# A change to a kernel

A Trainium2 kernel in raw Bass. Each change is traced through the code before it is run; then its result is given, and at the end why.

## The inputs

From the reference program:

~~~python
D_MODEL = 2048
BATCH = 1
SEQ = 256
DEPTH = 1
N_META = 16
CHUNK = 128
Q_BLOCK = 128
RET_HEADS = 8
RET_QK_DIM = 128
RET_V_DIM = 128
MLA_HEADS = 8
MLA_NOPE = 128
MLA_ROPE = 64
MLA_V = 128
MLA_Q_RANK = 512
MLA_KV_RANK = 256
D_MIX = RET_HEADS * RET_V_DIM + MLA_HEADS * MLA_V
IN_SIZES = (RET_HEADS * RET_QK_DIM, RET_HEADS * RET_QK_DIM, RET_HEADS * RET_V_DIM,
            RET_HEADS * RET_V_DIM, MLA_Q_RANK, MLA_KV_RANK, MLA_ROPE)
D_IN = sum(IN_SIZES)
D_FF = 5632
ROPE_THETA = 10000.0
EPS = 1e-6
kernel_name = "hymba_retnet_mla_macaron_sandwich"
_drawn_inputs = setup_inputs
def setup_inputs(seed: int = 0) -> dict:
    key = jax.random.key(seed)
    ks = jax.random.split(key, 24)
    L = DEPTH
    return {
        "x": jax.random.normal(ks[0], (BATCH, SEQ, D_MODEL), jnp.float32),
        "meta_tokens": jax.random.normal(ks[1], (N_META, D_MODEL), jnp.float32),
        "ffn1_pre_norm": _gain(ks[2], (L, D_MODEL)),
        "ffn1_w_gate": _normal(ks[3], (L, D_MODEL, D_FF), D_MODEL),
        "ffn1_w_up": _normal(ks[4], (L, D_MODEL, D_FF), D_MODEL),
        "ffn1_w_down": _normal(ks[5], (L, D_FF, D_MODEL), D_FF),
        "ffn1_post_norm": _gain(ks[6], (L, D_MODEL)),
        "mix_pre_norm": _gain(ks[7], (L, D_MODEL)),
        "w_in": _normal(ks[8], (L, D_MODEL, D_IN), D_MODEL),
        "ret_group_norm": _gain(ks[9], (L, RET_HEADS * RET_V_DIM)),
        "mla_q_norm": _gain(ks[10], (L, MLA_Q_RANK)),
        "mla_w_uq": _normal(ks[11], (L, MLA_Q_RANK, MLA_HEADS * (MLA_NOPE + MLA_ROPE)), MLA_Q_RANK),
        "mla_kv_norm": _gain(ks[12], (L, MLA_KV_RANK)),
        "mla_w_uk": _normal(ks[13], (L, MLA_KV_RANK, MLA_HEADS * MLA_NOPE), MLA_KV_RANK),
        "mla_w_uv": _normal(ks[14], (L, MLA_KV_RANK, MLA_HEADS * MLA_V), MLA_KV_RANK),
        "w_out": _normal(ks[15], (L, D_MIX, D_MODEL), D_MIX),
        "mix_post_norm": _gain(ks[16], (L, D_MODEL)),
        "ffn2_pre_norm": _gain(ks[17], (L, D_MODEL)),
        "ffn2_w_gate": _normal(ks[18], (L, D_MODEL, D_FF), D_MODEL),
        "ffn2_w_up": _normal(ks[19], (L, D_MODEL, D_FF), D_MODEL),
        "ffn2_w_down": _normal(ks[20], (L, D_FF, D_MODEL), D_FF),
        "ffn2_post_norm": _gain(ks[21], (L, D_MODEL)),
    }
def setup_inputs(seed=0):
    import zlib
    import numpy as np
    out = dict(_drawn_inputs(seed))
    spreads = {}
    factors = {'ffn1_pre_norm': 2.695,
     'ffn1_post_norm': 3.858,
     'ret_group_norm': 33.688,
     'mla_q_norm': 8.0,
     'mla_kv_norm': 8.0,
     'mix_post_norm': 11.242,
     'ffn2_pre_norm': 18.984,
     'ffn2_post_norm': 33.92}
    for name, (base, spread) in spreads.items():
        noise = np.random.default_rng([zlib.crc32(name.encode()), seed]).standard_normal(out[name].shape)
        drawn = base * np.exp(spread * noise) if base else spread * noise
        out[name] = __import__('jax').numpy.asarray(drawn.astype(out[name].dtype))
    for name, factor in factors.items():
        out[name] = (out[name] * factor).astype(out[name].dtype)
    return out
~~~

## The kernel

This version passes the check below. Parts that the changes do not touch are left out, as marked.

~~~python
from contextlib import ExitStack
import numpy as np
import concourse.bass as bass
from concourse import mybir
ACT = mybir.ActivationFunctionType
ALU = mybir.AluOpType
AX = mybir.AxisListType
F32 = mybir.dt.float32
F32R = mybir.dt.float32r
P = 128
DM, FF = 2048, 5632
REAL, META = 256, 16
TOK = REAL + META
KC = DM // P
HEADS, DH, ROPE = 8, 128, 64
Q_RANK, KV_RANK = 512, 256
QC, CC = Q_RANK // P, KV_RANK // P
EPS = 1e-6
MLA_SCALE = float(DH + ROPE) ** -0.5
PAIRS = HEADS // 2
# ... lines 21 to 24 left out
FFN_UNITS = 12 * SEGS
# ... lines 26 to 28 left out
U_FFN = (0, FFN_UNITS + PRE_UNITS + PAIRS * (PAIR_UNITS + OUT_UNITS))
U_PRE = FFN_UNITS
U_MIX = U_PRE + PRE_UNITS
U_ALL = U_FFN[1] + FFN_UNITS
C_RQ, C_RK, C_RV, C_RG = 0, 1024, 2048, 3072
C_CQ, C_CKV, C_KR = 4096, 4608, 4864
A_FFN = (0, 4 + 4 * SEGS + 4 + 4 * PAIRS)
A_MIX = 4 + 4 * SEGS
# ... lines 37 to 43 stand in the diff
GAINS = G_KV + CC
def pair_unit(p, j):
    if isinstance(p, int):
        return U_MIX + (j if p == 0 else PAIR_UNITS + 15 * (p - 1) + j)
    raise TypeError("give loops their own base")
def constants():
    pos = np.concatenate([META + np.arange(REAL), np.arange(META)]).astype(np.float32)
# ... lines 51 to 57 left out
    mask = np.zeros((2, P, TOK))
    mask[0, :, 0:P], mask[0, :, P:REAL] = tri, -1e30
    mask[1, :, P:REAL] = tri
    log_g = np.log(1.0 - 2.0 ** (-5.0 - np.arange(HEADS)))
# ... lines 62 to 65 left out
    dm = np.exp((META + n[None, :] - np.arange(META)[:, None])[None] * log_g[:, None, None]) * DH ** -0.5
    f = lambda a: np.ascontiguousarray(a, dtype=np.float32)
    return {
        "rope_ret": f(rope(DH)), "rope_mla": f(rope(ROPE)), "mask": f(mask),
        "decay": f(d.reshape(PAIRS, 2, P, 3 * P).transpose(0, 2, 1, 3)),
        "decay_meta": f(dm.reshape(PAIRS, 2, META, REAL).transpose(0, 2, 1, 3)),
        "ident": f(np.eye(P)),
    }
def build(nc, a, out):
    ctx = ExitStack()
    with ctx:
        def sb(name, shape, dt=F32):
            return ctx.enter_context(nc.sbuf_tensor(name, shape, dt))
        def sem(name):
            return ctx.enter_context(nc.semaphore(name))
# ... lines 81 to 89 left out
        tmp = sb("tmp", [P, 4, TOK])
        gains = sb("gains", [P, GAINS])
        ident = sb("ident_sb", [P, P])
        ones = sb("ones", [P, P])
        rope_ret = sb("rope_ret_sb", [P, 2, TOK])
        rope_mla = sb("rope_mla_sb", [P, 2, TOK])
        mask = sb("mask_sb", [P, 2, TOK])
        ssq = sb("ssq", [P, TOK])
# ... lines 98 to 104 stand in the diff
        cq_lo = sb("cq_lo", [P, QC, REAL], F32R)
        h = hT[:, :].rearrange("p (c n) -> p c n", c=KC)
        acc_t = acc[:, :].rearrange("p (c n) -> p c n", c=KC)
        sil, act = tmp[:, 0:2, :], tmp[:, 2:4, :]
        swap, prod, probs = tmp[:, 0, :], tmp[:, 1, :], tmp[:, 2:4, :]
# ... lines 110 to 123 left out
        MIX = TOK + 3 * REAL + 2 * 640 + 2 * 3 * P + 2 * REAL + 2 * TOK + QC * REAL
# ... lines 125 to 131 left out
        keep = carve(mix, 2 * TOK + QC * REAL, 2 * TOK + QC * REAL)[:, 0, :]
# ... lines 133 to 138 left out
        x_sb = acc[:, 0:2 * DM].rearrange("p (t d) -> p t d", t=2)
        meta_sb = mix[0:META, 0:DM]
        gain_rows = mix[0:GAINS, DM:DM + P]
        bank = [ctx.enter_context(nc.psum_tensor(f"bank{i}", [P, 512], F32)) for i in range(8)]
        spill = nc.dram_tensor("h_spill", (P, KC * TOK), F32).ap()
        gains_in = sem("gains_in")
        consts_in = sem("consts_in")
        tables_in = sem("tables_in")
# ... lines 147 to 150 left out
        unit_used = sem("unit_used")
        ones_set = sem("ones_set")
        gains_tr = sem("gains_tr")
# ... lines 154 to 159 stand in the diff
        squared = sem("squared")
        pool_step = sem("pool_step")
# ... lines 162 to 168 stand in the diff
        up_scaled = sem("up_scaled")
        gate_scaled = sem("gate_scaled")
        silu_done = sem("silu_done")
# ... lines 172 to 223 left out
        def split_parts(u0, kind):
            if kind == "kr":
                src = slot(raw, u0, k=KC, n=KC * ROPE)
                hi, lo = (slot(r, u0, k=KC).rearrange("p k (r n) -> p k r n", r=2) for r in (w_hi, w_lo))
                return [(src, hi[:, :, r, :], lo[:, :, r, :]) for r in range(2)]
            if kind == "uq":
                src = slot(raw, u0, k=QC, n=QC * 384).rearrange("p k (h n) -> p k h n", h=2)
                hi, lo = (slot(r, u0, k=QC, n=QC * 384) for r in (w_hi, w_lo))
                cut = [(slice(0, DH), slice(0, 2 * DH)), (slice(DH, DH + ROPE), slice(2 * DH, 384))]
                return [(src[:, :, :, a_], *(x[:, :, b_].rearrange("p k (h n) -> p k h n", h=2) for x in (hi, lo)))
                        for a_, b_ in cut]
            n = CC * 256 if kind == "ukv" else UNIT
            return [tuple(x[:, u0 % SLOTS, 0:n] for x in (raw, w_hi, w_lo))]
        def pair_kind(j):
            return {8: "uq", 9: "ukv", 10: "ukv"}.get(j, "full")
        kt = {name: a[name].rearrange("(k p) n -> p k n", p=P) for name in
# ... lines 240 to 245 stand in the diff
            def load(u, u0, halves):
                if not (isinstance(u, int) and u < SLOTS):
                    sp.wait_ge(lo_ready, u - SLOTS + 1)
                for d, s in halves:
                    sp.dma_start(d, s).then_inc(raw_full[u0 % SLOTS], 16)
            def gate_up(u, u0, w, col, kh):
                v = slot(raw, u0, k=8)
                load(u, u0, [(v[:, 4 * i:4 * i + 4, :],
                              kt[w][:, 8 * kh + 4 * i:8 * kh + 4 * i + 4, bass.ds(col, 256)])
                             for i in range(2)])
            def down(u, u0, w, k0, k1, q):
                v = slot(raw, u0, k=4)
                load(u, u0, [(v[:, 2 * i:2 * i + 2, :], kt[w][:, bass.ds(k, 2), q * 512:q * 512 + 512])
                             for i, k in enumerate((k0, k1))])
            def ffn_loads(f, between=None):
                g, up, dn = (f"ffn{f + 1}_w_{x}" for x in ("gate", "up", "down"))
                U = U_FFN[f]
# ... lines 263 to 269 stand in the diff
                with sp.Fori(0, SEGS - 1) as i:
                    u0 = U + 8
                    u = sp.snap(i * 12 + u0)
                    col0 = sp.snap(i * SEG + SEG)
                    col1 = sp.snap(i * SEG + SEG + 256)
                    k0 = sp.snap(i * 4)
                    k1 = sp.snap(i * 4 + 2)
                    half(u, u0, col0)
                    for q in range(4):
                        down(u + 4 + q, u0 + 4 + q, dn, k0, k1, q)
                    half(u + 8, u0 + 8, col1)
                for q in range(4):
                    u = U + FFN_UNITS - 4 + q
                    down(u, u, dn, 4 * SEGS - 4, 4 * SEGS - 2, q)
            def pair_loads(u, u0, c256, c384, p2):
                for b, c in enumerate((C_RK, C_RQ, C_RV, C_RG)):
                    for kh in range(2):
                        gate_up(u + 2 * b + kh, u0 + 2 * b + kh, "w_in", c256[c], kh)
                v = slot(raw, u0 + 8, k=QC, n=QC * 384)
# ... lines 289 to 291 left out
                for j, w in enumerate(("mla_w_uk", "mla_w_uv")):
                    v = slot(raw, u0 + 9 + j, k=CC, n=CC * 256)
# ... lines 294 to 296 left out
                if not isinstance(p2, int):
                    sp.wait_ge(ret_masked, p2)
            sp.dma_start(meta_sb, a["meta_tokens"]).then_inc(x_in[0], 16)
            def x_loads(pieces):
# ... lines 301 to 308 stand in the diff
            v = slot(raw, u, k=KC, n=KC * ROPE)
            load(u, u, [(v[:, 8 * i:8 * i + 8, :], kt["w_in"][:, 8 * i:8 * i + 8, C_KR:C_KR + ROPE])
                        for i in range(2)])
            for b in range(2):
                for kh in range(2):
                    u = U_PRE + 3 + 2 * b + kh
                    gate_up(u, u, "w_in", C_CQ + 256 * b, kh)
            sp.wait_ge(h_ready, 2 * KC)
            sp.dma_start(spill, hT[:, :]).then_inc(spilled, 16)
            def decay_load(src_p):
                sp.dma_start(decay, a["decay"][src_p]).then_inc(decay_in, 16)
                sp.dma_start(decay_meta[0:META], a["decay_meta"][src_p]).then_inc(decay_in, 16)
            cols = {c: c for c in (0, C_RK, C_RV, C_RG)}
            pair_loads(U_MIX, U_MIX, cols, 0, 0)
            sp.wait_ge(lat_normed, 2)
            decay_load(0)
            with sp.Fori(0, PAIRS - 1) as i:
                u0 = U_MIX + PAIR_UNITS
                u = sp.snap(i * 15 + u0)
                cols = {c: sp.snap(i * 256 + (256 + c)) for c in (0, C_RK, C_RV, C_RG)}
                c384 = sp.snap(i * 384 + 384)
                p2 = sp.snap(i * 2 + 2)
                k0 = sp.snap(i * 2)
                k1 = sp.snap(i * 2 + HEADS)
                d0 = sp.snap(i * (P * 6 * P) + P * 6 * P)
                dm0 = sp.snap(i * (META * 2 * REAL) + META * 2 * REAL)
                pair_loads(u, u0, cols, c384, p2)
                dsrc = a["decay"].rearrange("a p h n -> (a p h n)")[bass.ds(d0, P * 6 * P)]
                sp.dma_start(decay, dsrc.rearrange("(p h n) -> p h n", p=P, h=2)).then_inc(decay_in, 16)
                msrc = a["decay_meta"].rearrange("a p h n -> (a p h n)")[bass.ds(dm0, META * 2 * REAL)]
                sp.dma_start(decay_meta[0:META], msrc.rearrange("(p h n) -> p h n", p=META, h=2)).then_inc(decay_in, 16)
# ... lines 340 to 344 left out
            sp.wait_ge(spilled, 16)
            sp.wait_ge(mix_ready, 4 * PAIRS)
            sp.dma_start(hT[:, :], spill).then_inc(reloaded, 16)
            ffn_loads(1)
            for b in range(4):
                for t in range(2):
                    sp.wait_ge(out_ready, 2 * b + t + 1)
                    sp.dma_start(out[t * P:(t + 1) * P, b * 512:(b + 1) * 512],
                                 raw[:, t, b * 512:(b + 1) * 512]).then_inc(stored, 16)
            sp.wait_ge(stored, 16 * 8)
        @block.gpsimd
        def _(pool):
            steps = [0]
            nc.gpsimd.memset(ones[:, :], 1.0).then_inc(ones_set, 1)
            nc.gpsimd.memset(eps, EPS).then_inc(ones_set, 1)
            nc.gpsimd.memset(ckv_hi[:, :, TOK:].bitcast(F32), 0.0).then_inc(pad_zero, 1)
            nc.gpsimd.memset(ckv_lo[:, :, TOK:].bitcast(F32), 0.0).then_inc(pad_zero, 1)
            def accumulate(src, c, last):
                if c == 0:
                    return
                n = src(c).shape[-1]
                so_far = src(0) if c == 1 else ssq[:, 0:n]
                if c > 1:
                    pool.wait_ge(pool_step, steps[0])
                add = nc.gpsimd.tensor_tensor(ssq[:, 0:n], so_far, src(c), ALU.add)
                if c == last:
                    add.then_inc(ssq_ready, 1)
                else:
                    add.then_inc(pool_step, 1)
                    steps[0] += 1
            def sum_output(norm, sq0, n):
                pool.wait_ge(ms_done, norm)
                for c in range(12):
                    pool.wait_ge(squared, sq0 + c + 1)
                    accumulate(lambda k: tmp[:, k % 4, 0:n], c, 11)
            def sum_residual(norm, sq0, n):
                if norm:
                    pool.wait_ge(ms_done, norm)
                for c in range(KC):
                    pool.wait_ge(squared, sq0 + c + 1)
# ... lines 385 to 390 stand in the diff
            sum_output(1, 16, TOK)
            add_to_residual(0, TOK)
            sum_residual(2, 32, TOK)
# ... lines 394 to 400 left out
        def _(act_e):
            def copy(o, i):
                return nc.scalar.activation(o, i, ACT.Copy)
            def split(u, u0, kind="full", filled=0):
                act_e.wait_ge(raw_full[u0 % SLOTS], filled + FILL * (u0 // SLOTS + 1))
                if not (isinstance(u, int) and u < SLOTS):
                    act_e.wait_ge(unit_used, u - SLOTS + 1)
                for src, hi, _ in split_parts(u0, kind):
                    last = copy(hi, src)
# ... lines 410 to 417 stand in the diff
                nc.scalar.activation(hn_hi[:, c, 0:n], h[:, c, 0:n], ACT.Copy, scale=gains[:, g:g + 1]).then_inc(hn_hi_done, 1)
            def square_residual(c, n):
                nc.scalar.activation(acc_t[:, c, 0:n], h[:, c, 0:n], ACT.Square).then_inc(squared, 1)
            def residual_operand(stage, n):
                for c in range(KC):
                    operand_hi(stage, c, n)
                    square_residual(c, n)
            def square_output(stage, q, n):
                for i in range(4):
                    c = 4 * q + i
                    if q < 3 or i == 3:
                        act_e.wait_ge(acc_ready, A_DONE[stage] + q + 1)
                    else:
                        act_e.wait_ge(tile_added, 3 * stage + i + 1)
                    if c == KC - 1:
                        act_e.wait_ge(ssq_ready, 2 * stage + 2)
                    elif q > 0:
                        act_e.wait_ge(pool_step, POOL_OUT[stage] + max(c - 4, 1))
                    nc.scalar.activation(tmp[:, i, 0:n], acc_t[:, c, 0:n], ACT.Square).then_inc(squared, 1)
            def ffn(f, n, tail):
                U = U_FFN[f]
# ... lines 439 to 447 left out
                for j in range(2 - f, 8):
                    split(U + j + 2, U + j + 2)
# ... lines 450 to 457 left out
                with act_e.Fori(0, SEGS - 1) as i:
                    u0 = U + 8
# ... lines 460 to 462 left out
                    for j in range(12):
                        split(u + (j + 2), u0 + j + 2, filled=filled)
# ... lines 465 to 471 left out
                        if j == 11:
                            act_hi(c0 + 2, 1)
# ... lines 474 to 479 stand in the diff
                        square_output(stage, q - 1, n)
                square_output(stage, 3, n)
                if stage < 2:
                    tail(u + 4)
            def swap_halves(index, src, n, width):
# ... lines 485 to 487 left out
                for b in range(P // width):
                    o = b ^ 1
                    last = copy(swap[b * width:(b + 1) * width, 0:n], src[o * width:(o + 1) * width, 0:n])
                last.then_inc(swapped, 1)
            def pair_projections(j, u, r0, h0, first):
# ... lines 493 to 508 left out
                if j == 9:
                    for c in range(2):
                        copy(mla_k[:, c, :], bank[(3, 0)[c]][:, 0:TOK]).then_inc(mk_ready, 1)
                    for c in range(2):
# ... lines 513 to 515 left out
                        copy(ret_v[0:META, c, REAL:], b[0:META, REAL:3 * P]).then_inc(v_ready, 1)
            def attention(j, h0, m0):
# ... lines 518 to 522 left out
                if j == 2:
                    exps(h0)
                    for c in range(2):
                        act_e.wait_ge(ret_ms, h0 + c + 1)
                        nc.scalar.activation(ret_rs[:, c, :], bank[4 + 2 * c][:, 0:REAL], ACT.Sqrt, bias=eps, scale=1.0 / DH).then_inc(ret_std, 1)
# ... lines 528 to 539 left out
            def exps(hd):
                for t in range(2):
                    act_e.wait_ge(neg_max, hd * 2 + (t + 1))
                    nc.scalar.activation(probs[:, t, :], probs[:, t, :], ACT.Exp, bias=small[:, 4 + t:5 + t],
                                         accum_out=small[:, 6 + t:7 + t]).then_inc(exp_done, 1)
            def probs_copy(hd):
                act_e.wait_ge(probs_tr, hd + 1)
                copy(sc[:, 0, 0:3 * P], bank[5][:, 0:3 * P])
                copy(sc[0:META, 0, 3 * P:640], bank[7][0:META, 0:REAL]).then_inc(probsT_ready, 1)
            def mix_hi_ret(h0, m0, c):
                act_e.wait_ge(ret_f, h0 + c + 1)
                copy(dn_hi[:, c, 0:REAL], ret_o[:, c, :]).then_inc(mix_hi_done, 1)
            def mix_hi_mla(hd, c):
# ... lines 553 to 568 stand in the diff
                if c == 0:
                    act_e.wait_ge(gains_ready, 1)
                operand_hi(0, c, TOK)
            split(3, 3)
# ... lines 573 to 576 left out
            def tail1(u):
                split(u + 2, u + 2, kind="kr" if u + 2 == U_PRE + 2 else "full")
# ... lines 579 to 585 left out
            def latent_std(index, rank, n):
                act_e.wait_ge(lat_ms, index + 1)
                nc.scalar.activation(rstd[:, 0:n], bank[7][:, 0:n], ACT.Sqrt, bias=eps, scale=1.0 / rank).then_inc(lat_std, 1)
            def latent_hi(before, tiles, n, f, dst):
                for c in range(tiles):
                    act_e.wait_ge(lat_normed, before + c + 1)
                    copy(dst[:, c, 0:n], f[:, c, 0:n]).then_inc(lat_hi_done, 1)
            for j in range(1, PRE_UNITS):
                u = U_PRE + j
# ... lines 595 to 634 left out
            def tail2(u):
                if u + 2 <= last:
                    split(u + 2, u + 2)
# ... lines 638 to 644 left out
        def _(pe):
            mm = nc.tensor.matmul
            def mm3(o, w, wl, x, xl, first, last):
                mm(o, w, x, start=first, stop=False)
                mm(o, w, xl, start=False, stop=False)
                return mm(o, wl, x, start=False, stop=last)
            def first_unit(u, u0, kh, banks, n, fine, after=None):
# ... lines 652 to 654 left out
                for k in range(8):
                    kk = 8 * kh + k
                    pe.wait_ge(hn_ready, fine + kk + 1)
                    for c in range(2):
                        cs = slice(c * P, (c + 1) * P)
                        last = mm3(bank[banks[c]][:, 0:n], wh[:, k, cs], wl[:, k, cs],
                                   hn_hi[:, kk, 0:n], hn_lo[:, kk, 0:n], kk == 0, kk == KC - 1)
                    if k == 7:
# ... lines 663 to 673 stand in the diff
                        last = mm3(bank[banks[c]][:, 0:n], wh[:, k, cs], wl[:, k, cs],
                                   hn_hi[:, kk, 0:n], hn_lo[:, kk, 0:n], kk == 0, kk == KC - 1)
                last.then_inc(unit_used, 1)
            def down_unit(u, u0, q, n, tiles=False, second=None):
# ... lines 678 to 684 left out
                for i, ks in parts:
# ... lines 686 to 690 left out
                        cs = slice(i * P, (i + 1) * P)
                        last = mm3(o, wh[:, k, cs], wl[:, k, cs], dn_hi[:, k, 0:n], dn_lo[:, k, 0:n],
                                   k == 0, k == 3)
# ... lines 694 to 707 stand in the diff
                A = A_FFN[f] + 4
                for j in range(8):
                    banks = ((0, 1), (2, 3), (4, 5), (6, 7))[j // 2]
                    if j < 2:
                        first_unit(U + j, U + j, j, banks, n, 2 * KC * f, after if f == 0 else None)
                        continue
                    if j == 2 and f == 0:
                        pe.wait_ge(gains_in, 16 * 8)
                        pe.wait_ge(h_ready, KC)
                        nc.tensor.transpose(bank[7][:, 0:GAINS], gain_rows, ident[0:GAINS, 0:GAINS]).then_inc(gains_tr, 1)
                    if j == 5:
                        if f == 0:
# ... lines 720 to 727 stand in the diff
                    c0 = pe.snap(i * 4 + (ch + 4))
                    a0 = pe.snap(i * 4 + A)
                    for j in range(4):
# ... lines 731 to 735 left out
                        proj_unit(u + j, u0 + j, j % 2, ((0, 1), (2, 3))[j // 2], n)
# ... lines 737 to 748 left out
                    for j in range(4):
                        if j == 0:
                            pe.wait_ge(acc_ready, a0 + 3)
                        proj_unit(u + (8 + j), u0 + 8 + j, j % 2, ((4, 5), (6, 7))[j // 2], n)
# ... lines 753 to 760 left out
            def pair_projections(j, u, u0, r0, h0, p0):
# ... lines 762 to 769 left out
                if j == 8:
                    pe.wait_ge(lo_ready, u + 9)
                    pe.wait_ge(vT_ready, h0 + 2)
                    pe.wait_ge(lat_ready, CC + QC)
# ... lines 774 to 803 left out
                if j == 10:
# ... lines 805 to 807 left out
                    for r in range(3):
# ... lines 809 to 815 left out
                        ts = slice(r * P, (r + 1) * P)
# ... lines 817 to 824 left out
            def attention(g, h0, r0, p1):
                if g == 0:
                    pe.wait_ge(rotated, r0 + 4)
                    pe.wait_ge(v_ready, h0 + 2)
                    for c in range(2):
# ... lines 830 to 833 left out
                        mm(m[0:META, 0:REAL], k[:, REAL:TOK], q, start=True, stop=True).then_inc(ret_scores, 1)
# ... lines 835 to 840 left out
                if g == 2:
                    for c in range(2):
                        pe.wait_ge(ret_sq_done, h0 + c + 1)
                        mm(bank[4 + 2 * c][:, 0:REAL], ones[:, :], ret_sq[:, c, :], start=True, stop=True).then_inc(ret_ms, 1)
# ... lines 845 to 854 left out
            def mla_s(h0, c, r0, p1):
                pe.wait_ge(mk_ready, h0 + 2)
                pe.wait_ge(rotated, r0 + 5)
                rows = slice(64 * c, 64 * c + 64)
                for t in range(2):
                    ts = slice(t * P, (t + 1) * P)
                    b = bank[(5, 7)[t]][:, 0:TOK]
                    mm(b, mla_q[:, c, ts], mla_k[:, c, :], start=True, stop=False)
                    mm(b, mla_qr[rows, ts], mla_kr[rows, :], start=False, stop=True).then_inc(mla_scores, 1)
            def mla_t(hd):
# ... lines 865 to 867 left out
                tr(bank[5][:, P:REAL], probs[:, 1, 0:P], ident[:, :])
                tr(bank[5][:, REAL:3 * P], probs[:, 1, P:REAL], ident[:, :])
                tr(bank[7][0:META, 0:P], probs[:, 0, REAL:TOK], ident[:, :])
                tr(bank[7][0:META, P:REAL], probs[:, 1, REAL:TOK], ident[:, :]).then_inc(probs_tr, 1)
            def mla_o(h0, c):
# ... lines 873 to 875 left out
                values(bank[4 + 2 * c], (mla_v[:, 0, cs], mla_v[:, 1, cs]), mla_v[0:META, 2, cs],
                       sc[:, 0, :]).then_inc(mla_out, 1)
            pe.wait_ge(consts_in, 32)
            nc.tensor.transpose(bank[0][:, 0:KC], gain_rows[0:KC, :], ident[0:KC, 0:KC]).then_inc(gains_tr, 1)
            def transpose_x(c):
# ... lines 881 to 883 left out
                if c >= X_AHEAD:
                    pe.wait_ge(h_ready, c - X_AHEAD + 1)
                cs = slice(c * P, (c + 1) * P)
                for t in range(2):
                    nc.tensor.transpose(b[:, t * P:(t + 1) * P], x_sb[:, t, cs], ident[:, :])
                nc.tensor.transpose(b[:, REAL:TOK], meta_sb[:, cs], ident[0:META, 0:META]).then_inc(x_tr, 1)
            for c in range(X_AHEAD):
                transpose_x(c)
            pe.wait_ge(gains_ready, 1)
# ... lines 893 to 898 stand in the diff
            pe.wait_ge(lo_ready, u + 1)
            wh, wl = slot(w_hi, u, k=KC), slot(w_lo, u, k=KC)
            for k in range(KC):
                last = mm3(bank[2][:, 0:TOK], wh[:, k, :], wl[:, k, :], hn_hi[:, k, :], hn_lo[:, k, :],
                           k == 0, k == KC - 1)
            last.then_inc(unit_used, 1)
# ... lines 905 to 911 stand in the diff
                    last = mm(bank[7][:, 0:n], ones[:, :], lat_sq[:, c, 0:n], start=(c == 0), stop=(c == tiles - 1))
                last.then_inc(lat_ms, 1)
            for j in range(PAIR_UNITS):
# ... lines 915 to 921 stand in the diff
                    pe.wait_ge(lat_read, CC + 2)
                if j == 3:
                    pe.wait_ge(lat_std, 1)
                    latent_sum(CC, QC, REAL)
# ... lines 926 to 960 left out
            for g in range(7):
                attention(g, HEADS - 2, 1 + 5 * (PAIRS - 1), PAIRS)
            pe.wait_ge(mix_ready, 4 * PAIRS)
            for q in range(4):
                if q > 1:
                    pe.wait_ge(acc_ready, a0 + q - 1)
# ... lines 967 to 979 stand in the diff
                            tr.then_inc(out_tr, 1)
        @block.vector
        def _(dve):
            tt, stt, ts = nc.vector.tensor_tensor, nc.vector.scalar_tensor_tensor, nc.vector.tensor_scalar
            class Own:
                n, turn, per = 0, None, 0
                def wait(self):
                    dve.wait_ge(dve_step, self.n if self.turn is None else self.turn * self.per + self.n)
                def step(self, ins):
                    ins.then_inc(dve_step, 1)
                    self.n += 1
            own = Own()
            def split(u, u0, kind="full"):
                dve.wait_ge(hi_ready, u + 1)
                for src, hi, lo in split_parts(u0, kind):
                    last = tt(lo, src, hi.bitcast(F32), ALU.subtract)
                last.then_inc(lo_ready, 1)
            def add_group(u, q, ready, n):
# ... lines 998 to 1000 left out
                for i in range(4):
                    c = 4 * q + i
                    b = bank[(4 if q % 2 == 0 else 0) + i][:, 0:n]
                    last = tt(acc_t[:, c, 0:n], acc_t[:, c, 0:n], b, ALU.add)
                last.then_inc(acc_ready, 1)
            def last_units(stage, u, tail):
                n = (TOK, REAL, REAL)[stage]
                for q in range(3):
                    tail(u + q)
                    add_group(u + q, q, A_DONE[stage] + q - 3, n)
                tail(u + 3)
                dve.wait_ge(acc_ready, A_DONE[stage])
                for i in range(4):
                    if i < 3:
                        dve.wait_ge(tile_done, 3 * stage + i + 1)
                    else:
                        dve.wait_ge(unit_used, u + 4)
                    t = acc_t[:, 12 + i, 0:n]
# ... lines 1019 to 1045 stand in the diff
                U = U_FFN[f]
                ch = 44 * f
                A = A_FFN[f] + 4
                def gate_scale(u, c0, first_bank):
                    dve.wait_ge(unit_used, u + 1)
                    for c in range(2):
                        if not (isinstance(c0, int) and c0 + c < 2):
                            dve.wait_ge(act_done, c0 + c - 1)
                        tt(sil[:, c, 0:n], bank[first_bank + c][:, 0:n], r_pre[:, 0:n], ALU.mult).then_inc(gate_scaled, 1)
                def up_times(u, c0, first_bank):
                    dve.wait_ge(unit_used, u + 1)
                    for c in range(2):
                        if not (isinstance(c0, int) and c0 + c < 2):
                            dve.wait_ge(act_ready, c0 + c - 1)
                        tt(act[:, c, 0:n], bank[first_bank + c][:, 0:n], r_pre[:, 0:n], ALU.mult).then_inc(up_scaled, 1)
                    for c in range(2):
                        dve.wait_ge(silu_done, c0 + c + 1)
                        dve.wait_ge(up_scaled, c0 + c + 1)
                        tt(act[:, c, 0:n], sil[:, c, 0:n], act[:, c, 0:n], ALU.mult).then_inc(act_done, 1)
                def act_lo(c0, half):
                    for c in range(2):
                        dve.wait_ge(act_hi_done, c0 + c + 1)
                        k = 2 * half + c
                        tt(dn_lo[:, k, 0:n], act[:, c, 0:n], dn_hi[:, k, 0:n].bitcast(F32), ALU.subtract).then_inc(act_ready, 1)
# ... lines 1070 to 1102 left out
            def rotate(index, src, n, table, dst, factor=None):
# ... lines 1104 to 1106 left out
                own.wait()
                last = tt(dst, prod[:, 0:n], swap[:, 0:n], ALU.add)
                if factor is not None:
                    own.step(last)
                    own.wait()
# ... lines 1112 to 1114 left out
            def pair_projections(j, u, r0, h0, p0):
# ... lines 1116 to 1121 left out
                if j == 5:
                    dve.wait_ge(unit_used, u + 6)
                    for c in range(2):
                        tt(ret_vT[:, c, :], bank[c][:, 0:TOK], r_pre[:, :], ALU.mult).then_inc(vT_ready, 1)
                if j == 7:
                    dve.wait_ge(unit_used, u + 8)
                    for c in range(2):
                        tt(ret_gate[:, c, :], bank[2 + c][:, 0:REAL], r_pre[:, 0:REAL], ALU.mult).then_inc(rg_scaled, 1)
                if j == 8:
                    rotate(r0 + 4, bank[2], REAL, rope_mla, mla_qr)
                if j == 10:
# ... lines 1133 to 1135 left out
                    nc.vector.tensor_copy(mla_v[0:META, 2, :], bank[3][0:META, 0:REAL]).then_inc(mv_ready, 1)
            def attention(j, h0, p0):
                if j == 0:
                    dve.wait_ge(decay_in, p0 * 32 + 32)
                    for c in range(2):
                        dve.wait_ge(ret_scores, h0 + c + 1)
                        tt(sc[:, c, 0:3 * P], bank[4 + 2 * c][:, 0:3 * P], decay[:, c, :], ALU.mult)
                        tt(sc[0:META, c, 3 * P:640], bank[5 + 2 * c][0:META, 0:REAL], decay_meta[0:META, c, :], ALU.mult).then_inc(ret_masked, 1)
# ... lines 1144 to 1155 left out
            def softmax(hd):
                for t in range(2):
                    b = bank[(5, 7)[t]][:, 0:TOK]
                    dve.wait_ge(mla_scores, hd * 2 + (t + 1))
                    own.step(stt(out=probs[:, t, :], in0=b, scalar=MLA_SCALE, in1=mask[:, t, :], op0=ALU.mult, op1=ALU.add))
                    own.wait()
                    own.step(nc.vector.reduce_max(small[:, 2 + t:3 + t], probs[:, t, :], AX.X))
                    own.wait()
                    ts(small[:, 4 + t:5 + t], small[:, 2 + t:3 + t], -1.0, None, ALU.mult).then_inc(neg_max, 1)
                for t in range(2):
                    dve.wait_ge(exp_done, hd * 2 + (t + 1))
                    own.step(nc.vector.reciprocal(small[:, 10 + t:11 + t], small[:, 6 + t:7 + t]))
                    own.wait()
                    ts(probs[:, t, :], probs[:, t, :], small[:, 10 + t:11 + t], None, ALU.mult).then_inc(probs_ready, 1)
            def group_norm(h0, p0, c):
                dve.wait_ge(ret_std, h0 + c + 1)
                dve.wait_ge(gate_ready, h0 + c + 1)
                own.step(nc.vector.reciprocal(ret_rs[:, c, :], ret_rs[:, c, :]))
                own.wait()
                own.step(tt(ret_o[:, c, :], ret_o[:, c, :], ret_rs[:, c, :], ALU.mult))
                own.wait()
                stt(out=ret_o[:, c, :], in0=ret_o[:, c, :], scalar=small[:, 8 + c:9 + c], in1=ret_gate[:, c, :],
                    op0=ALU.mult, op1=ALU.mult).then_inc(ret_f, 1)
                dve.wait_ge(mix_hi_done, p0 * 4 + (c + 1))
                tt(dn_lo[:, c, 0:REAL], ret_o[:, c, :], dn_hi[:, c, 0:REAL].bitcast(F32), ALU.subtract).then_inc(mix_ready, 1)
# ... lines 1181 to 1192 stand in the diff
                    nc.vector.tensor_copy(h[:, c, :], bank[2 + c % X_AHEAD][:, 0:TOK]).then_inc(h_ready, 1)
                if c >= 2:
                    operand_lo(0, c - 2, TOK)
            split(3, 3)
            dve.wait_ge(gains_tr, 2)
            ts(gains[:, G_POST[0]:G_POST[0] + KC], bank[7][:, G_POST[0]:G_POST[0] + KC], 0.5, None, ALU.mult)
            ts(gains[:, G_POST[2]:G_POST[2] + KC], bank[7][:, G_POST[2]:G_POST[2] + KC], 0.5, None, ALU.mult)
            nc.vector.tensor_copy(gains[:, G_PRE[1]:G_POST[2]], bank[7][:, G_PRE[1]:G_POST[2]])
            nc.vector.tensor_copy(gains[:, G_RET:GAINS], bank[7][:, G_RET:GAINS]).then_inc(gains_ready, 1)
            def tail1(u):
                split(u + 2, u + 2, kind="kr" if u + 2 == U_PRE + 2 else "full")
# ... lines 1204 to 1206 left out
            dve.wait_ge(tables_in, 48)
            def latent_read(u, before, tiles, n, banks, f):
                dve.wait_ge(unit_used, u + 1)
                for c in range(tiles):
                    tt(f[:, before + c, 0:n], bank[banks[c]][:, 0:n], r_pre[:, 0:n], ALU.mult).then_inc(lat_read, 1)
            def latent_norm(index, before, tiles, n, f, gain, hi, lo):
                dve.wait_ge(lat_std, index + 1)
                own.step(nc.vector.reciprocal(rstd[:, 0:n], rstd[:, 0:n]))
                own.wait()
                for c in range(tiles):
                    stt(out=f[:, c, 0:n], in0=f[:, c, 0:n], scalar=gains[:, gain + c:gain + c + 1],
                        in1=rstd[:, 0:n], op0=ALU.mult, op1=ALU.mult).then_inc(lat_normed, 1)
                for c in range(tiles):
                    dve.wait_ge(lat_hi_done, before + c + 1)
                    tt(lo[:, c, 0:n], f[:, c, 0:n], hi[:, c, 0:n].bitcast(F32), ALU.subtract).then_inc(lat_ready, 1)
# ... lines 1222 to 1233 left out
            own.wait()
# ... lines 1235 to 1295 left out
~~~

## The check

Each version is built for the chip and then run in the instruction-level simulator with its race detector on. The run must end, and the outputs must be finite and agree with the reference within bounds. A version can fail by a data race, a semaphore race, a deadlock, NaN or inf, wrong values, a read of memory that it has not written, or a refusal by the build. The simulator fills memory that was never written with NaN and refuses most reads of bytes that still belong to an earlier tile.

## Change 1, to the kernel above

~~~diff
--- before.py
+++ after.py
@@ -37,7 +37,7 @@
 A_DONE = tuple(a + 4 + 4 * (n - 1) for a, n in ((A_FFN[0], SEGS), (A_MIX, PAIRS), (A_FFN[1], SEGS)))
 POOL_OUT = (14, 38, 62)
 X_AHEAD = 6
-UNIT_AT_CHUNK = (0, 6, 12)
+UNIT_AT_CHUNK = (3, 8, 13)
 G_PRE, G_POST = (0, 2 * KC, 4 * KC), (KC, 3 * KC, 5 * KC)
 G_RET = 6 * KC
 G_Q, G_KV = G_RET + HEADS, G_RET + HEADS + QC
@@ -98,7 +98,7 @@
         rstd = sb("rstd", [P, TOK])
         r_pre = sb("r_pre", [P, TOK])
         small = sb("small", [P, 16])
-        eps = small[:, 0:1]
+        eps, root = small[:, 0:1], small[:, 12:15]
         ckv_hi = sb("ckv_hi", [P, CC, 3 * P], F32R)
         ckv_lo = sb("ckv_lo", [P, CC, 3 * P], F32R)
         cq_hi = sb("cq_hi", [P, QC, REAL], F32R)
@@ -154,6 +154,7 @@
         gains_ready = sem("gains_ready")
         x_tr = sem("x_tr")
         h_ready = sem("h_ready")
+        h_last = sem("h_last")
         post_scaled = sem("post_scaled")
         tile_done = sem("tile_done")
         tile_added = sem("tile_added")
@@ -162,7 +163,9 @@
         ssq_ready = sem("ssq_ready")
         ms_done = sem("ms_done")
         std_done = sem("std_done")
-        rstd_done = sem("rstd_done")
+        diag_done = sem("diag_done")
+        spread = sem("spread")
+        r_kept = sem("r_kept")
         dve_step = sem("dve_step")
         hn_hi_done = sem("hn_hi_done")
         hn_ready = sem("hn_ready")
@@ -240,6 +243,8 @@
               ("ffn1_w_gate", "ffn1_w_up", "ffn1_w_down", "ffn2_w_gate", "ffn2_w_up",
                "ffn2_w_down", "w_in", "mla_w_uq", "mla_w_uk", "mla_w_uv", "w_out")}
         FILL = 32
+        def by_dve(c):
+            return c % 3 == 2
         block = ctx.enter_context(nc.Block())
         @block.sync
         def _(sp):
@@ -263,7 +268,7 @@
                 def half(u, u0, col, between=None):
                     for j, (w, kh) in enumerate(((g, 0), (g, 1), (up, 0), (up, 1))):
                         gate_up(u + j, u0 + j, w, col, kh)
-                        if between is not None and j < 2:
+                        if between is not None and j < 3:
                             between(j)
                 half(U, U, 0, between)
                 half(U + 4, U + 4, 256)
@@ -301,8 +306,20 @@
                 for i in pieces:
                     cs = slice(i * 512, (i + 1) * 512)
                     sp.dma_start(x_sb[:, :, cs], a["x"].rearrange("(t p) d -> p t d", p=P)[:, :, cs]).then_inc(x_in[i], 16)
+            def beside_first_units(j):
+                if j < 2:
+                    x_loads(((1, 2), (3,))[j])
+                    return
+                for name, at0, rows in (("ffn1_post_norm", G_POST[0], KC), ("mix_pre_norm", G_PRE[1], KC),
+                                        ("mix_post_norm", G_POST[1], KC), ("ffn2_pre_norm", G_PRE[2], KC),
+                                        ("ffn2_post_norm", G_POST[2], KC), ("ret_group_norm", G_RET, HEADS),
+                                        ("mla_q_norm", G_Q, QC), ("mla_kv_norm", G_KV, CC)):
+                    sp.dma_start(gain_rows[at0:at0 + rows, :],
+                                 a[name].rearrange("o (c p) -> (o c) p", p=P)).then_inc(gains_in, 16)
+                for t, name in ((rope_ret, "rope_ret"), (rope_mla, "rope_mla"), (mask, "mask")):
+                    sp.dma_start(t[:, :, :], a[name].rearrange("t p n -> p t n")).then_inc(tables_in, 16)
             x_loads((0,))
-            ffn_loads(0, between=lambda j: x_loads(((1, 2), (3,))[j]))
+            ffn_loads(0, between=beside_first_units)
             for kh in range(2):
                 gate_up(U_PRE + kh, U_PRE + kh, "w_in", C_CKV, kh)
             u = U_PRE + 2
@@ -385,6 +402,8 @@
                     accumulate(lambda k: acc_t[:, k, 0:n], c, KC - 1)
             def add_to_residual(stage, n):
                 for c in range(KC):
+                    if stage == 2 and by_dve(c):
+                        continue
                     pool.wait_ge(post_scaled, KC * stage + c + 1)
                     nc.gpsimd.tensor_tensor(h[:, c, 0:n], h[:, c, 0:n], acc_t[:, c, 0:n], ALU.add).then_inc(h_ready, 1)
             sum_residual(0, 0, TOK)
@@ -410,8 +429,10 @@
                 last.then_inc(hi_ready, 1)
             def std(norm, n):
                 act_e.wait_ge(ms_done, norm + 1)
-                dst = rstd if norm % 2 else r_pre
-                nc.scalar.activation(dst[:, 0:n], bank[7][:, 0:n], ACT.Sqrt, bias=eps, scale=1.0 / DM).then_inc(std_done, 1)
+                last = nc.scalar.activation(root[:, 0:2], bank[7][:, 0:2], ACT.Sqrt, bias=eps, scale=1.0 / DM)
+                if n == TOK:
+                    last = nc.scalar.activation(root[0:META, 2:3], bank[7][0:META, 2:3], ACT.Sqrt, bias=small[0:META, 0:1], scale=1.0 / DM)
+                last.then_inc(std_done, 1)
             def operand_hi(stage, c, n):
                 act_e.wait_ge(h_ready, stage * KC + c + 1)
                 g = G_PRE[stage] + c
@@ -474,6 +495,7 @@
                 last_units(2 * f, U + FFN_UNITS - 4, tail)
             def last_units(stage, u, tail):
                 n = (TOK, REAL, REAL)[stage]
+                nc.scalar.activation(small[:, 15:16], eps, ACT.Sqrt)
                 for q in range(4):
                     tail(u + q)
                     if q > 0:
@@ -553,16 +575,7 @@
                 act_e.wait_ge(mla_out, hd + 1)
                 copy(dn_hi[:, 2 + c, 0:REAL], bank[4 + 2 * c][:, 0:REAL]).then_inc(mix_hi_done, 1)
             act_e.dma_start(ident[:, :], a["ident"]).then_inc(consts_in, 16)
-            for name, at0, rows in (("ffn1_pre_norm", G_PRE[0], KC), ("ffn1_post_norm", G_POST[0], KC),
-                                    ("mix_pre_norm", G_PRE[1], KC), ("mix_post_norm", G_POST[1], KC),
-                                    ("ffn2_pre_norm", G_PRE[2], KC), ("ffn2_post_norm", G_POST[2], KC),
-                                    ("ret_group_norm", G_RET, HEADS), ("mla_q_norm", G_Q, QC),
-                                    ("mla_kv_norm", G_KV, CC)):
-                act_e.dma_start(gain_rows[at0:at0 + rows, :], a[name].rearrange("o (c p) -> (o c) p", p=P)
-                                ).then_inc(consts_in if at0 == 0 else gains_in, 16)
-            act_e.dma_start(rope_ret[:, :, :], a["rope_ret"].rearrange("t p n -> p t n")).then_inc(tables_in, 16)
-            act_e.dma_start(rope_mla[:, :, :], a["rope_mla"].rearrange("t p n -> p t n")).then_inc(tables_in, 16)
-            act_e.dma_start(mask[:, :, :], a["mask"].rearrange("t p n -> p t n")).then_inc(tables_in, 16)
+            act_e.dma_start(gain_rows[0:KC, :], a["ffn1_pre_norm"].rearrange("o (c p) -> (o c) p", p=P)).then_inc(consts_in, 16)
             for c in range(KC):
                 if c in UNIT_AT_CHUNK:
                     split(UNIT_AT_CHUNK.index(c), UNIT_AT_CHUNK.index(c))
@@ -663,11 +676,13 @@
                         last.then_inc(unit_used, 1)
                     if after is not None:
                         after(kk)
-            def proj_unit(u, u0, kh, banks, n):
+            def proj_unit(u, u0, kh, banks, n, between=None):
                 pe.wait_ge(lo_ready, u + 1)
                 wh, wl = slot(w_hi, u0, k=8), slot(w_lo, u0, k=8)
                 last = None
                 for c in range(2):
+                    if c == 1 and between is not None:
+                        between()
                     for k in range(8):
                         kk = 8 * kh + k
                         cs = slice(c * P, (c + 1) * P)
@@ -694,14 +709,25 @@
                     if tiles and i < 3:
                         last.then_inc(tile_done, 1)
                 last.then_inc(unit_used, 1)
+            def token_tiles(n):
+                return [(0, P), (P, REAL), (REAL, TOK)][:3 if n == TOK else 2]
             def feature_sum(norm, n):
                 pe.wait_ge(ssq_ready, norm + 1)
-                last = mm(bank[7][:, 0:n], ones[:, :], ssq[:, 0:n], start=True, stop=norm % 2 == 0)
-                if norm % 2:
-                    for i in range(4):
-                        pe.wait_ge(squared, KC * norm + 12 + i + 1)
-                        last = mm(bank[7][:, 0:n], ones[:, :], tmp[:, i, 0:n], start=False, stop=i == 3)
+                terms = 5 if norm % 2 else 1
+                for k in range(terms):
+                    if k > 0:
+                        pe.wait_ge(squared, KC * norm + 12 + k)
+                    src = ssq if k == 0 else tmp[:, k - 1, :]
+                    for t, (t0, t1) in enumerate(token_tiles(n)):
+                        last = mm(bank[7][0:t1 - t0, t:t + 1], src[:, t0:t1], ones[:, 0:1], start=k == t == 0,
+                                  stop=k == terms - 1, skip_group_check=True)
                 last.then_inc(ms_done, 1)
+            def spread_factor(norm, n):
+                pe.wait_ge(diag_done, norm + 1)
+                for t0, t1 in token_tiles(n):
+                    last = mm(bank[7][:, t0:t1], ones[0:t1 - t0, :], rstd[0:t1 - t0, t0:t1], start=t0 == 0,
+                              stop=True, skip_group_check=True)
+                last.then_inc(spread, 1)
             def ffn(f, n, after=None):
                 U = U_FFN[f]
                 ch = 44 * f
@@ -720,8 +746,9 @@
                             pe.wait_ge(gains_ready, 2)
                         feature_sum(4 * f, n)
                     if j == 6:
-                        pe.wait_ge(std_done, 4 * f + 1)
-                    proj_unit(U + j, U + j, j % 2, banks, n)
+                        pe.wait_ge(r_kept, 2 * f + 1)
+                    proj_unit(U + j, U + j, j % 2, banks, n,
+                              between=(lambda: spread_factor(4 * f, n)) if j == 5 else None)
                 with pe.Fori(0, SEGS - 1) as i:
                     u0 = U + 8
                     u = pe.snap(i * 12 + u0)
@@ -893,6 +920,7 @@
             pe.wait_ge(ones_set, 2)
             ffn(0, TOK, after=lambda kk: transpose_x(kk + X_AHEAD) if kk + X_AHEAD < KC else None)
             feature_sum(1, TOK)
+            spread_factor(1, TOK)
             for j in range(2):
                 first_unit(U_PRE + j, U_PRE + j, j, (0, 1), TOK, KC)
             u = U_PRE + 2
@@ -905,7 +933,8 @@
             for j in range(4):
                 if j == 2:
                     feature_sum(2, TOK)
-                proj_unit(U_PRE + 3 + j, U_PRE + 3 + j, j % 2, ((3, 4), (5, 6))[j // 2], REAL)
+                proj_unit(U_PRE + 3 + j, U_PRE + 3 + j, j % 2, ((3, 4), (5, 6))[j // 2], REAL,
+                          between=(lambda: spread_factor(2, TOK)) if j == 2 else None)
             def latent_sum(before, tiles, n):
                 for c in range(tiles):
                     pe.wait_ge(lat_sqd, before + c + 1)
@@ -915,7 +944,7 @@
                 if j == 0:
                     pe.wait_ge(lat_read, CC)
                 if j == 1:
-                    pe.wait_ge(std_done, 3)
+                    pe.wait_ge(r_kept, 2)
                     latent_sum(0, CC, TOK)
                 if j == 2:
                     pe.wait_ge(rotated, 1)
@@ -967,13 +996,19 @@
                 u = U_FFN[1] - 4 + q
                 down_unit(u, u, q, REAL, tiles=q == 3)
             feature_sum(3, REAL)
+            spread_factor(3, REAL)
             ffn(1, REAL)
             feature_sum(5, REAL)
-            pe.wait_ge(rstd_done, 6)
+            spread_factor(5, REAL)
             for b in range(4):
                 for i in range(4):
                     c = 4 * b + i
-                    pe.wait_ge(h_ready, 3 * KC + c + 1)
+                    if by_dve(c):
+                        pe.wait_ge(h_last, c // 3 + 1)
+                    else:
+                        pe.wait_ge(h_ready, 3 * KC + c + 1 - c // 3)
+                    if c == KC - 4:
+                        pe.wait_ge(post_scaled, 3 * KC)
                     for t in range(2):
                         tr = nc.tensor.transpose(bank[4 * t + b][:, i * P:(i + 1) * P], h[:, c, t * P:(t + 1) * P], ident[:, :])
                         if i == 3:
@@ -1019,27 +1054,40 @@
                     tt(t, t, bank[i][:, 0:n], ALU.add).then_inc(tile_added if i < 3 else acc_ready, 1)
                 if stage < 2:
                     tail(u + 4)
-            def invert(norm, t, n):
+            def token_factor(norm, n):
                 dve.wait_ge(std_done, norm + 1)
-                nc.vector.reciprocal(t[:, 0:n], t[:, 0:n]).then_inc(rstd_done, 1)
-                dve.wait_ge(rstd_done, norm + 1)
+                own.step(nc.vector.reciprocal(root[:, 0:2], root[:, 0:2]))
+                if n == TOK:
+                    own.step(nc.vector.reciprocal(root[0:META, 2:3], root[0:META, 2:3]))
+                own.wait()
+                for t in range(2):
+                    last = ts(rstd[:, t * P:(t + 1) * P], ident[:, :], root[:, t:t + 1], None, ALU.mult)
+                if n == TOK:
+                    last = ts(rstd[0:META, REAL:TOK], ident[0:META, 0:META], root[0:META, 2:3], None, ALU.mult)
+                last.then_inc(diag_done, 1)
+                dve.wait_ge(spread, norm + 1)
             def operand_lo(stage, c, n):
                 dve.wait_ge(hn_hi_done, stage * KC + c + 1)
                 g = G_PRE[stage] + c
                 stt(out=hn_lo[:, c, 0:n], in0=h[:, c, 0:n], scalar=gains[:, g:g + 1], in1=hn_hi[:, c, 0:n].bitcast(F32),
                     op0=ALU.mult, op1=ALU.subtract).then_inc(hn_ready, 1)
             def post_norm(stage, n):
-                invert(2 * stage + 1, rstd, n)
+                token_factor(2 * stage + 1, n)
                 LAG = 3
                 for c in range(KC + LAG):
                     if c < KC:
                         g = G_POST[stage] + c
                         stt(out=acc_t[:, c, 0:n], in0=acc_t[:, c, 0:n], scalar=gains[:, g:g + 1],
-                            in1=rstd[:, 0:n], op0=ALU.mult, op1=ALU.mult).then_inc(post_scaled, 1)
+                            in1=bank[7][:, 0:n], op0=ALU.mult, op1=ALU.mult).then_inc(post_scaled, 1)
+                    if stage == 2 and 0 < c < KC and by_dve(c - 1):
+                        dve.wait_ge(post_scaled, 2 * KC + c)
+                        tt(h[:, c - 1, 0:n], h[:, c - 1, 0:n], acc_t[:, c - 1, 0:n], ALU.add).then_inc(h_last, 1)
                     if c >= LAG and stage < 2:
                         operand_lo(stage + 1, c - LAG, n)
             def pre_norm(norm, n):
-                invert(norm, r_pre, n)
+                token_factor(norm, n)
+                nc.vector.tensor_copy(r_pre[:, 0:n], bank[7][:, 0:n]).then_inc(r_kept, 1)
+                dve.wait_ge(r_kept, norm // 2 + 1)
                 for q in range(4):
                     nc.vector.memset(acc_t[:, 4 * q:4 * q + 4, :], 0.0).then_inc(acc_ready, 1)
             def ffn(f, n, tail):
@@ -1181,12 +1229,11 @@
             def mla_lo(h0, p0, c):
                 dve.wait_ge(mix_hi_done, p0 * 4 + (c + 3))
                 tt(dn_lo[:, 2 + c, 0:REAL], bank[4 + 2 * c][:, 0:REAL], dn_hi[:, 2 + c, 0:REAL].bitcast(F32), ALU.subtract).then_inc(mix_ready, 1)
-            split(0, 0)
             dve.wait_ge(gains_tr, 1)
             nc.vector.tensor_copy(gains[:, 0:KC], bank[0][:, 0:KC]).then_inc(gains_ready, 1)
             dve.wait_ge(gains_ready, 1)
             for c in range(KC + 2):
-                if c in UNIT_AT_CHUNK[1:]:
+                if c in UNIT_AT_CHUNK:
                     split(UNIT_AT_CHUNK.index(c), UNIT_AT_CHUNK.index(c))
                 if c < KC:
                     dve.wait_ge(x_tr, c + 1)
~~~

### Trace

**Step 1. Hunks in order.**
- `UNIT_AT_CHUNK` becomes (3, 8, 13): order of the first splits.
- `root = small[:, 12:15]`, three columns per token tile.
- Semaphores: `h_last`, `diag_done`, `spread` and `r_kept` appear; `rstd_done` goes.
- `by_dve(c)`: c = 2, 5, 8, 11, 14.
- SP: `between` also runs at j = 2, where eight gain DMAs and three table DMAs are issued.
- Pool: skips `by_dve` tiles at stage 2.
- ACT: `std` writes `root`; `last_units` gains a Sqrt into `small[:, 15:16]`; most of its DMAs leave.
- PE: `feature_sum` gives token columns in bank 7; `spread_factor` rewrites bank 7; `proj_unit` gains `between`; output waits change.
- DVE: `token_factor` replaces `invert`; `post_norm` reads bank 7; `pre_norm` copies it to `r_pre`; five residual adds; the first split moves.

**Step 2. Can the later first splits starve PE?** ACT reaches `split(0, 0)` at c = 3 after `operand_hi` 0 to 2, needing `h_ready` 3. DVE supplies these at c = 0 to 2 from transposes 0 to 2, issued before `ffn`. DVE at c = 3 then splits unit 0, so unit 0 starts. `after(0)` and `after(1)` issue transposes 6 and 7. The second needs `hn_ready` 2, which DVE gives at c = 3.

At c = 8 both engines need `h_ready` 8, hence transpose 7, already issued. Transposes 14 and 15 fall in unit 1 at kk = 8 and 9; that unit needs split 1, done at c = 8, and `hn_ready` 9 and 10, given at c = 10 and 11. Split 2 at c = 13 needs transpose 12 only, issued after kk = 6. No cycle appears.

**Step 3. DMA counts.** `consts_in` gets `ident` and one gain: 2·16 = 32, as `pe.wait_ge(consts_in, 32)` asks. The tuple moved to SP has eight names, so `gains_in` reaches 128 = 16·8. Three tables give 48 for `dve.wait_ge(tables_in, 48)`. The DMAs follow unit 2's load. `SLOTS` is unprinted, but the loop strides 12 and 15 must preserve slot indices, so 3 fits, and unit 2 then has no wait. The destinations are unchanged.

**Step 4. Do the new sums accumulate correctly?** `mm(bank[7][0:t1 - t0, t:t + 1], src[:, t0:t1], ones[:, 0:1], ...)` has K = 128, M = 128, 128, 16 and N = 1, giving each token's sum on its own partition. `start=k == t == 0` is true only for the first matmul. That one covers all four quadrants, so the Trainium skill's PSUM page has it clear the bits of the whole bank there. Columns 1 and 2 find clear bits and overwrite; for odd norms k = 1 to 4 then add. The term waits are 16·norm + 13 to 16, matching the old i + 1. For odd norms a second `start` on column 1 would have broken column 0, and there is none.

**Step 5. Is everything that `std` reads written?** It reads `bank[7][:, 0:2]`, full, and `bank[7][0:META, 2:3]`, 16 rows, only when n is TOK. `eps` was set before `ones_set` 2, awaited by PE before `ffn`, so ACT is ordered through `ms_done`. The dummy Sqrt comes in `last_units`, after `std(0)`. Column 15 is outside `root` and every printed `small` column; other use in left-out lines is not visible.

**Step 6. The diagonal.** DVE inverts `root`, increments `dve_step`, then `own.wait()` covers both reciprocals before the `ts` reads. `rstd[:, 0:256]` receives two 128×128 diagonals, and `rstd[0:16, 256:272]` a 16×16 one. `ident` reaches DVE through consts_in → PE → `gains_tr`. `spread_factor` reads just those ranges with K = 128, 128, 16; column j sums to one nonzero term, its token's factor, on all 128 partitions. Only t0 = 0 starts; columns 128 to 271 find clear bits and overwrite.

Is bank 7 still being read by ACT then? `diag_done` follows `std_done`, so that read has ended. Later `latent_std` writes of `rstd` follow PE's `lat_ms`, after the spread that reads it.

**Step 7. Who may overwrite bank 7 while DVE reads it?**
- Norms 0 and 4: unit 6 uses banks 6 and 7 after `r_kept` 1 or 3. Increments come at norms 0, 2, 4, giving 1, 2, 3; DVE's own wait `norm // 2 + 1` agrees.
- Norm 2: `latent_sum` follows `r_kept` 2. Pair unit 0's bank choice is left out.
- Norms 1 and 3: the next `feature_sum` needs `ssq_ready`, hence sixteen new squares, hence all `h_ready` and all `post_scaled`. The units between use banks 0 to 5.
- Norm 5: chunk 12 begins b = 3, whose t = 1 bank is 7. `pe.wait_ge(post_scaled, 3 * KC)` stands before it.

The `stt` has one PSUM tensor input beside SBUF `acc_t` and a pointer scalar from SBUF, so the skill's limit of one PSUM tensor input holds.

**Step 8. Can waiting inside a projection unit deadlock?** At unit 5, PE issues `feature_sum(0)`, c = 0, then waits `diag_done` 1; `unit_used` 6 has not been given. With three slots, ACT's split of unit 8 needs `unit_used` 6, so `std` must precede that split. Splits 4 to 7 need at most 5. The call sites of `std` and `pre_norm` are left out. `feature_sum` sits at unit 5, so a call at that index is safe; a call after the unit 8 split would hang. The same question holds at unit U_PRE + 5, and again the call is unprinted. DVE must have `r_pre` before its first `gate_scale`, which pushes the call early. This stays an open risk, not a finding.

**Step 9. The shared last residual.** Pool does c = 0, 1, 3, 4, ...; for those the wait 48 + c + 1 − c//3 gives 49, 50, 51, 52, and at c = 15 it is 59 = 48 + 11. Eleven Pool tiles match. DVE adds c − 1 at c = 3, 6, 9, 12, 15 after `post_scaled` 32 + c, already issued; `h_last` reaches 5, and PE waits c//3 + 1 = 1 to 5. The adds touch different chunks of `h` from Pool's. Banks 0 to 6 are safe because DVE's earlier reads precede its `post_scaled` increments.

**Step 10. Counters.** `token_factor` adds two or three steps to `own.n`, a count taken as the code is built; in loops the wait is `turn * per + n`, so a larger base carries through. How the loop sets `per` and `turn` is left out. `r_pre` is written by DVE under `r_kept`, then read by DVE. No printed wait on `rstd_done` remains.

**Step 11. Weighing.** No fault is shown. The riskiest new access is DVE's direct reading of bank 7 in `post_norm` while PE moves on; at the end `pe.wait_ge(post_scaled, 3 * KC)` closes it, and earlier the `ssq_ready` chain does. The residual doubt is a hang from the unprinted `std` placement. The forecast is a pass.

Verdict before the run: it passes the check (chance of passing: 81 in 100).

### Result

The version passed the check.

## Why change 1 passed

A near version failed with a data race:

~~~text
PsumBankConflict: PSUM bank conflict (core 0): PE WRITE(bank7) and the earlier DVE READ(bank7) both use PSUM bank 7, partitions 0-31, and nothing orders them: the earlier instruction is DVE instruction #1514 and engine PE is only synchronized with DVE instructions through #1511.
[cut]
~~~

From that version to this one:

~~~diff
--- before.py
+++ after.py
@@ -155,4 +155,5 @@
         x_tr = sem("x_tr")
         h_ready = sem("h_ready")
+        h_last = sem("h_last")
         post_scaled = sem("post_scaled")
         tile_done = sem("tile_done")
@@ -243,4 +244,6 @@
                "ffn2_w_down", "w_in", "mla_w_uq", "mla_w_uk", "mla_w_uv", "w_out")}
         FILL = 32
+        def by_dve(c):
+            return c % 3 == 2
         block = ctx.enter_context(nc.Block())
         @block.sync
@@ -400,4 +403,6 @@
             def add_to_residual(stage, n):
                 for c in range(KC):
+                    if stage == 2 and by_dve(c):
+                        continue
                     pool.wait_ge(post_scaled, KC * stage + c + 1)
                     nc.gpsimd.tensor_tensor(h[:, c, 0:n], h[:, c, 0:n], acc_t[:, c, 0:n], ALU.add).then_inc(h_ready, 1)
@@ -999,5 +1004,10 @@
                 for i in range(4):
                     c = 4 * b + i
-                    pe.wait_ge(h_ready, 3 * KC + c + 1)
+                    if by_dve(c):
+                        pe.wait_ge(h_last, c // 3 + 1)
+                    else:
+                        pe.wait_ge(h_ready, 3 * KC + c + 1 - c // 3)
+                    if c == KC - 4:
+                        pe.wait_ge(post_scaled, 3 * KC)
                     for t in range(2):
                         tr = nc.tensor.transpose(bank[4 * t + b][:, i * P:(i + 1) * P], h[:, c, t * P:(t + 1) * P], ident[:, :])
@@ -1070,4 +1080,7 @@
                         stt(out=acc_t[:, c, 0:n], in0=acc_t[:, c, 0:n], scalar=gains[:, g:g + 1],
                             in1=bank[7][:, 0:n], op0=ALU.mult, op1=ALU.mult).then_inc(post_scaled, 1)
+                    if stage == 2 and 0 < c < KC and by_dve(c - 1):
+                        dve.wait_ge(post_scaled, 2 * KC + c)
+                        tt(h[:, c - 1, 0:n], h[:, c - 1, 0:n], acc_t[:, c - 1, 0:n], ALU.add).then_inc(h_last, 1)
                     if c >= LAG and stage < 2:
                         operand_lo(stage + 1, c - LAG, n)
~~~

The weak place is the end of the kernel. `post_norm` now reads its factor straight from PSUM, `in1=bank[7][:, 0:n]`, in sixteen `stt` instructions, while PE transposes the finished residual into `bank[4 * t + b]`. At c = 12, b = 3, so t = 1 writes bank 7.

The near version waited only on `pe.wait_ge(h_ready, 3 * KC + c + 1)`. At c = 12 that is 61, Pool's add of chunk 12, which needs `post_scaled` 45. The `stt` reads for chunks 13, 14 and 15 were still unordered. The message says PE is synchronized with DVE through #1511 while the bank 7 read is #1514. The gap of three fits chunks 12 and 15, so the pair is likely the last `stt` and the chunk 12 transpose; the message does not name the lines.

This version adds `if c == KC - 4:` with `pe.wait_ge(post_scaled, 3 * KC)`. Three stages give 16 each, so 48 is reached only when all sixteen last reads have completed.

The rule is in the message and the Trainium skill's PSUM page: two engines on one bank and quadrant need an order, and a semaphore on the reading instruction gives it. The residual waits alone still would not: at c = 12 they give 57, which again covers `post_scaled` 45 only (not run).

On a chip. No chip run of this version is shown, and a pass in the simulator leaves that open.

The trace in hindsight. The forecast was right. Step 7 decided it: chunk 12 begins b = 3, its t = 1 bank is 7, and the `post_scaled` wait of 48 stands before it. Step 9's recount also holds: eleven Pool tiles end at 59 and five DVE tiles at `h_last` 5.

One count in step 10 is false: `token_factor` calls `own.step` once, and a second time only when n is TOK, so it adds one or two steps to `own.n`, not two or three; the conclusion there does not rest on the number. Step 1's wording is also off: `root` has one column per token tile, three in all. Step 3 and step 8 took three slots by inference, since `SLOTS` is not printed. Step 5 placed the dummy Sqrt after `std(0)`, whose call is left out. Step 8 left the `std` and `pre_norm` call sites open, and step 7 left pair unit 0's banks open. The result settles, for the simulator, that the hang did not occur and that no bank 7 conflict was found there.

To carry over. When a factor moves from SBUF to being read directly from a PSUM bank, find the next PE write to that bank and check that its wait covers the last such read, not merely the read behind the chunk being consumed.
